# A change to a kernel

A Trainium2 kernel in raw Bass. Each change is traced through the code before it is run; then its result is given, and at the end why.

## The inputs

From the reference program:

~~~python
D_MODEL = 1024
BATCH = 1
SEQ = 256
DEPTH = 2
ROPE_THETA = 10000.0
MLA_HEADS = 8
MLA_NOPE_DIM = 64
MLA_ROPE_DIM = 32
MLA_V_DIM = 64
MLA_Q_RANK = 768
MLA_KV_RANK = 256
Q_BLOCK = 128
NSA_HEADS = 8
NSA_GROUPS = 2
NSA_HEADS_PER_GROUP = NSA_HEADS // NSA_GROUPS
NSA_HEAD_DIM = 64
CMP_BLOCK = 32
CMP_STRIDE = 16
CMP_HIDDEN = 2 * NSA_HEAD_DIM
SEL_BLOCK = 64
SEL_TOPN = 16
WINDOW = 512
NSA_Q_CHUNK = 64
FORCE_SCORE = 1e9
PEER_HEADS = 8
PEER_KEY_DIM = 128
PEER_N_KEYS = 128
PEER_N_EXPERTS = PEER_N_KEYS * PEER_N_KEYS
PEER_TOPK = 16
PEER_TOKEN_CHUNK = 128
DEEPNORM_ALPHA = (2 * DEPTH) ** 0.25
DEEPNORM_BETA = (8 * DEPTH) ** -0.25
LN_EPS = 1e-5
RMS_EPS = 1e-6
NEG_BIG = -1e30
MLA_MIX = MLA_HEADS * MLA_V_DIM
NSA_MIX = NSA_HEADS * NSA_HEAD_DIM
IN_WIDTHS = (MLA_Q_RANK, MLA_KV_RANK, MLA_ROPE_DIM, NSA_MIX,
             6 * NSA_GROUPS * NSA_HEAD_DIM, 3 * NSA_HEADS, 2 * D_MODEL)
IN_WIDTH = sum(IN_WIDTHS)
kernel_name = "hybrid_mla_nsa_peer_deepnorm"
~~~

The reference program's inputs, by name, type and shape:

~~~text
x: float32 [1, 256, 1024]
positions: int32 [1, 256]
ln_in_g: float32 [1024]
ln_in_b: float32 [1024]
w_in: float32 [2, 1024, 4408]
mla_q_norm: float32 [2, 768]
mla_w_uq: float32 [2, 768, 768]
mla_kv_norm: float32 [2, 256]
mla_w_ukv: float32 [2, 256, 1024]
nsa_cmp_k_pe: float32 [2, 32, 64]
nsa_cmp_k_w1: float32 [2, 2048, 128]
nsa_cmp_k_w2: float32 [2, 128, 64]
nsa_cmp_v_pe: float32 [2, 32, 64]
nsa_cmp_v_w1: float32 [2, 2048, 128]
nsa_cmp_v_w2: float32 [2, 128, 64]
w_branch_mla: float32 [2, 512, 1024]
w_branch_nsa: float32 [2, 512, 1024]
w_out: float32 [2, 1024, 1024]
ln1_g: float32 [2, 1024]
ln1_b: float32 [2, 1024]
peer_w_query: float32 [2, 1024, 1024]
peer_sub_keys: float32 [2, 8, 2, 128, 64]
peer_u: float32 [2, 16384, 1024]
peer_v: float32 [2, 16384, 1024]
ln2_g: float32 [2, 1024]
ln2_b: float32 [2, 1024]
~~~

## The kernel

This version passes the check below. Parts that the changes do not touch are left out, as marked.

~~~python
from contextlib import ExitStack
import numpy as np
import concourse.bass as bass
from concourse import mybir
F32 = mybir.dt.float32
F32R = mybir.dt.float32r
I32 = mybir.dt.int32
U32 = mybir.dt.uint32
BF16 = mybir.dt.bfloat16
ALU = mybir.AluOpType
ACT = mybir.ActivationFunctionType
AX = mybir.AxisListType
P = 128
SEQ, D, DEPTH = 256, 1024, 2
TT = SEQ // P
DK = D // P
HEADS = 8
NOPE, ROPE, VDIM = 64, 32, 64
QKD = NOPE + ROPE
Q_RANK, KV_RANK = 768, 256
HD = 64
GROUPS = 2
CMP_BLOCK, CMP_STRIDE = 32, 16
NCMP = (SEQ - CMP_BLOCK) // CMP_STRIDE + 1
NKEYS, TOPK = 128, 16
ALPHA = (2 * DEPTH) ** 0.25
LN_EPS, RMS_EPS, NEG = 1e-5, 1e-6, -1e30
MLA_SCALE, NSA_SCALE = QKD ** -0.5, HD ** -0.5
LOWEST = -3.0e38
TWO_PI = 2 * np.pi
PI_A = 6.28125
PI_B = np.round((TWO_PI - PI_A) * 2.0 ** 20) / 2.0 ** 20
PI_C = float(np.float32(TWO_PI - PI_A - PI_B))
ROUND = 12582912.0
C_KR = Q_RANK + KV_RANK
C_NQ = C_KR + ROPE
C_KV = C_NQ + HEADS * HD
C_NG = C_KV + 6 * GROUPS * HD
C_MG = C_NG + 3 * HEADS
GW = GROUPS * HD
COLS_A = [(C_NQ, 512), (C_KV, GW), (C_KV + 2 * GW, GW), (C_KV + 4 * GW, GW), (C_KV + 5 * GW, GW)]
ROT = HEADS + 3 * GROUPS
COLS_B = [(C_KV + GW, GW), (C_KV + 3 * GW, GW), (C_KR, ROPE), (C_NG, 3 * HEADS)]
WB = 2 * GW + ROPE + 3 * HEADS
SLOTS = 4
N_LAT, N_UQ, N_UKV, N_B, N_A, N_MG, N_BR, N_OUT, N_PQ = 8, 6, 2, 4, 8, 16, 8, 8, 8
MG_EARLY = 2
T_LAT = 0
T_UQ = T_LAT + N_LAT
T_B = T_UQ + N_UQ
T_UKV = T_B + N_B
T_MG = T_UKV + N_UKV
T_A = T_MG + MG_EARLY
T_MG2 = T_A + N_A
T_BR = T_MG2 + N_MG - MG_EARLY
MG_TILE = [T_MG + c for c in range(MG_EARLY)] + [T_MG2 + c for c in range(N_MG - MG_EARLY)]
T_OUT = T_BR + N_BR
T_PQ = T_OUT + N_OUT
FRONT = T_PQ + N_PQ
T_U = FRONT
T_V = T_U + NKEYS
NT = T_V + NKEYS
TURNS = NT // SLOTS
AHEAD = 3
assert NT % SLOTS == 0 and FRONT % SLOTS == 0
A_LAT, A_RMS, A_B, A_HID, A_KCVC, A_CS, A_ATT, A_BR, A_PQ, A_SCR, A_U, A_G = (
    0, 8, 10, 17, 19, 20, 24, 40, 48, 56, 64, 192)
ATT_ORDER = "F0 F1 O0 F2 O1 F3 O2 F4 F5 O3 F6 F7 O4 O5 O6 O7".split()
O_USE = [A_ATT + ATT_ORDER.index(f"O{k}") for k in range(8)]
MG_USE = [12, 13, 14, 15, 16, 18, 22, 23] + [A_ATT + ATT_ORDER.index(f"F{k}") for k in range(8)]
NACC = 256
R_RMS, R_HID, R_KCVC, R_CS, R_O, R_SCR, R_G = 0, 2, 3, 4, 6, 14, 22
NREADY = R_G + SEQ // 4
NG = SEQ // 4
HOTS = 4
X_XT, X_Q, X_K, X_NQ, X_KT, X_CD, X_PC, X_AT, X_XT2, X_PK = 0, 4, 8, 12, 16, 18, 20, 24, 42, 46
NTR = 48
W_UQ, W_UKV, W_A, W_OUT, W_V = range(5)
NWIDE = 5
R_LAT, R_LN1, R_LN2 = TT, TT + 1, 2 * TT + 1
OPEN = 1
UNITS = [("mla", 0), ("mla", 1), ("sel", 0), ("win", 0), ("sel", 1), ("win", 1)]
NU = len(UNITS) * TT
O_OF = [0, 1, 2, 2, 3, 3]
def unit(u):
    tt, i = divmod(u, len(UNITS))
    kind, hg = UNITS[i]
    tr = [X_AT + u] if tt == 0 else [X_AT + 6 + 2 * (u - 6), X_AT + 7 + 2 * (u - 6)]
    return kind, hg, tt, tt * 4 + O_OF[i], tr
class Steps:
    def __init__(self, eng, sem, base, per_pass, apart=None):
        self.eng, self.sem, self.base, self.per_pass, self.n = eng, sem, base, per_pass, 0
        self.apart = apart
    def link(self, ins):
        ins.then_inc(self.sem, 1)
        self.n += 1
        self.eng.wait_ge(self.sem, self.base + self.n)
        if self.apart is not None:
            self.eng.sem_inc(self.apart, 1)
    def mark(self, ins):
        ins.then_inc(self.sem, 1)
        self.n += 1
    def settle(self):
        self.eng.wait_ge(self.sem, self.base + self.n)
        if self.apart is not None:
            self.eng.sem_inc(self.apart, 1)
    def end(self):
        assert self.n == self.per_pass, (self.n, self.per_pass)
def build(nc, t, out):
    with ExitStack() as ctx:
        def sem(name):
            return ctx.enter_context(nc.semaphore(name))
        base = 16512
        def at(name, shape, dt, offset):
            return nc.alloc_sbuf_tensor_at(name, shape, dt, offset=base + offset)
        K = 1024
        big = at("big", [P, NKEYS, SEQ], F32, 0)
# ... lines 118 to 140 left out
        w1 = at("w1", [P, 2, 16, P], F32, 0)
        gates = at("gates", [P, 16, SEQ], F32, 88 * K)
        sq = at("sq", [P, 8, SEQ], F32, 104 * K)
        sc = at("sc", [P, 2, 4, SEQ], F32, 104 * K)
        pT = at("pT", [P, 2, 2, 512], F32, 112 * K)
        pcT = at("pcT", [16, HEADS, SEQ], F32, 120 * K)
        S0 = NKEYS - 16
        o = 128 * K
        xs = at("xs", [P, TT, D], F32, o)
        xT_hi = at("xT_hi", [P, DK, SEQ], F32R, o + 8 * K)
        xT_lo = at("xT_lo", [P, DK, SEQ], F32R, o + 16 * K)
        hot_i = at("hot_i", [P, HOTS, 4, P], F32, o + 8 * K)
        hot_j = at("hot_j", [P, HOTS, 4, P], F32, o + 16 * K)
        w_hi = at("w_hi", [P, SLOTS, SEQ], F32R, o + 16 * K)
        w_lo = at("w_lo", [P, SLOTS, SEQ], F32R, o + 20 * K)
        raw = at("raw", [P, SLOTS, 1024], F32, o + 24 * K)
        lo = at("lo", [P, SLOTS, 1024], F32R, o + 24 * K)
        hi = at("hi", [P, SLOTS, 1024], F32R, o + 40 * K)
        o += 56 * K
        where = [o]
        def small(name, shape, dt=F32):
            size = int(np.prod(shape[1:])) * (2 if dt == BF16 else 4)
            got = at(name, shape, dt, where[0])
            where[0] += (size + 31) // 32 * 32
            assert base + where[0] <= 229344
            return got
# ... lines 167 to 184 left out
        picksT = small("picksT", [P, 3, SEQ])
# ... lines 186 to 211 left out
        w2 = small("w2", [P, 2, HD])
        hid = small("hid", [P, 2, GROUPS * NCMP])
        kc = small("kc", [HD, GROUPS * NCMP])
        vc = small("vc", [16, GROUPS, HD])
        pos_i = small("pos_i", [P, TT], I32)
        pos_f = small("pos_f", [P, TT])
        freq = small("freq", [P, 48])
        ang = at("ang", [P, 4, TT, 48], F32, 0)
        warm = small("warm", [P, 2])
        acc = ctx.enter_context(nc.psum_tensor("acc", [P, 2, 512], F32))
        tr = ctx.enter_context(nc.psum_tensor("tr", [P, 2, 512], F32))
        wide = ctx.enter_context(nc.psum_tensor("wide", [P, TT, 1024], F32))
        loaded = [sem(f"loaded{s}") for s in range(SLOTS)]
        hi_done = sem("hi_done")
        lo_done = sem("lo_done")
        slot_free = [sem(f"slot_free{s}") for s in range(SLOTS)]
        acc_ready = sem("acc_ready")
        acc_read = [sem("acc_read0"), sem("acc_read1")]
        tr_ready = sem("tr_ready")
# ... lines 231 to 273 left out
        hot_i_odd = sem("hot_i_odd")
        hot_j_ready = sem("hot_j_ready")
        w_hi_done = sem("w_hi_done")
        w_lo_done = sem("w_lo_done")
        dve_step = sem("dve_step")
        route_step = sem("route_step")
        ln_step = sem("ln_step")
        pool_step = sem("pool_step")
        warm_step = sem("warm_step")
        stored = sem("stored")
        apart = sem("apart")
        block = ctx.enter_context(nc.Block())
        @block.sync
        def _(sp):
            for free in slot_free:
                sp.sem_inc(free, OPEN)
            sp.dma_start(pos_i[:], t["positions"]).then_inc(pos_loaded, 16)
            sp.dma_start(freq[:], t["freq"].partition_broadcast(P)).then_inc(pos_loaded, 16)
            for tt in range(TT):
                sp.dma_start(xs[:, tt], t["x"][:, tt]).then_inc(x_loaded[tt], 16)
            def load(l, src, first, turns):
                with sp.Fori(0, turns) as q:
                    for s in range(SLOTS):
                        turn = l * TURNS + (q + first // SLOTS)
                        sp.wait_ge(slot_free[s], OPEN + turn)
                        sp.dma_start(raw[:, s], src[l, q * SLOTS + s]).then_inc(loaded[s], 16)
            with sp.Fori(0, DEPTH) as l:
# ... lines 301 to 307 left out
        def _(pool):
            pst = Steps(pool, pool_step, 0, 10)
            def ln_load(i):
                for r in range(2):
                    pool.dma_start(ln_par[:, r], t["ln"][i, r].partition_broadcast(P)).then_inc(ln_loaded, 16)
# ... lines 313 to 327 left out
            def rsqrt(n, a, b):
                pool.wait_ge(var_ready, n + 1)
                nc.gpsimd.tensor_tensor(rstd[:, a:b], var[:, a:b], neg_half[:, a:b], ALU.pow).then_inc(rstd_ready, 1)
            for tt in range(TT):
                rsqrt(tt, tt, tt + 1)
            with pool.Fori(0, DEPTH) as l:
                pool.wait_ge(slot_free[SLOTS - 1], OPEN + l * TURNS)
                pool.dma_start(lat_g[:], t["lat_g"][l]).then_inc(small_loaded, 16)
                pool.dma_start(pe[:], t["cmp_pe"][l]).then_inc(small_loaded, 16)
                pool.dma_start(w2[:], t["cmp_w2"][l]).then_inc(small_loaded, 16)
                rsqrt(5 * l + R_LAT, 0, 2 * TT)
                pool.wait_ge(slot_free[(T_MG - 1) % SLOTS], OPEN + l * TURNS + (T_MG - 1) // SLOTS + 1)
                pool.dma_start(w1[:], t["cmp_w1"][l]).then_inc(w1_loaded, 16)
                pool.wait_ge(tr_ready, l * NTR + X_NQ)
# ... lines 342 to 353 left out
        def _(act):
            def split_hi(l, q, s):
                act.wait_ge(loaded[s], (l * TURNS + q + 1) * 16)
                nc.scalar.activation(hi[:, s], raw[:, s], ACT.Identity).then_inc(hi_done, 1)
            def tile_step(l, n):
                split_hi(l, (n + AHEAD) // SLOTS, (n + AHEAD) % SLOTS)
            def tile_used(l, q, s):
                act.wait_ge(slot_free[s], OPEN + l * TURNS + q + 1)
            def tr_copy(l, i, dst, src):
                act.wait_ge(tr_ready, l * NTR + i + 1)
                nc.scalar.activation(dst, src, ACT.Identity).then_inc(tr_read[i % 2], 1)
            def warm_up(func, n):
                nc.scalar.activation(warm[:, 1:2], warm[:, 0:1], func).then_inc(warm_step, 1)
                act.wait_ge(warm_step, n)
            act.wait_ge(consts_ready, 1)
            nc.scalar.activation(ident_r[:], ident[:], ACT.Identity).then_inc(masks_ready, 1)
# ... lines 370 to 373 left out
            with act.Fori(0, DEPTH) as l:
# ... lines 375 to 377 left out
                def transposed_hi(first, hi_first, dst):
                    for g in range(4):
                        act.wait_ge(tr_ready, l * NTR + first + g + 1)
                        nc.scalar.activation(dst(g), tr[:, (first + g) % 2].rearrange("p (c t) -> p c t", c=4),
                                             ACT.Identity).then_inc(tr_hi, 1)
                def xT_part(g):
                    tt, cg = divmod(g, 2)
                    return xT_hi[:, 4 * cg:4 * cg + 4, tt * P:(tt + 1) * P]
# ... lines 386 to 402 left out
                def gate_copy(c, split=True):
                    n, use = MG_TILE[c], MG_USE[c]
                    tile_used(l, n // SLOTS, n % SLOTS)
                    nc.scalar.activation(gates[:, c], acc[:, use % 2, :SEQ], ACT.Identity).then_inc(acc_read[use % 2], 1)
                    if split:
                        tile_step(l, n)
# ... lines 409 to 414 left out
                def heads_copy(i, part, width, bank, scale=1.0):
                    act.wait_ge(tr_ready, l * NTR + i + 1)
                    nc.scalar.activation(part, tr[:width, bank].rearrange("p (h t) -> p h t", h=4), ACT.Identity,
                                         scale=scale).then_inc(tr_read[bank], 1)
# ... lines 419 to 427 left out
                gate_copy(4)
                act.wait_ge(acc_ready, l * NREADY + R_HID + 1)
                nc.scalar.activation(hid[:], acc[:, A_HID % 2, :2 * GROUPS * NCMP].rearrange("p (c n) -> p c n", c=2),
                                     ACT.Gelu).then_inc(acc_read[A_HID % 2], 1)
                gate_copy(5)
                for tt in range(TT):
                    act.wait_ge(cmp_shifted, l * TT + tt + 1)
                    nc.scalar.activation(cs[:, tt, :, :NCMP], cs[:, tt, :, :NCMP], ACT.Exp).then_inc(cmp_exp, 1)
                gate_copy(6)
# ... lines 437 to 441 left out
                def copy_o(oi):
                    act.wait_ge(acc_ready, l * NREADY + R_O + oi + 1)
                    tt, i = divmod(oi, 4)
                    bank = O_USE[oi] % 2
                    nc.scalar.activation(oT_hi[:, i // 2, 2 * (i % 2):2 * (i % 2) + 2, tt * P:(tt + 1) * P],
                                         acc[:, bank, :256].rearrange("p (c t) -> p c t", c=2), ACT.Identity).then_inc(o_hi, 1)
                def copy_pT(u):
                    for kb, i in enumerate(unit(u)[4]):
                        if i % 2 == 0:
                            tr_copy(l, i, pT[:, u % 2, kb], tr[:, 0])
                def exp_scores(u):
                    tt = unit(u)[2]
                    if u >= 2:
                        act.wait_ge(tr_ready, l * NTR + unit(u - 2)[4][-1] + 1)
                    act.wait_ge(max_ready, l * NU + u + 1)
                    for h in range(4):
                        ins = nc.scalar.activation(sc[:, u % 2, h, :(tt + 1) * P],
                                                   wide[:, u % 2, 256 * h:256 * h + (tt + 1) * P],
                                                   ACT.Exp, bias=negmax[:, u % 2, h:h + 1],
                                                   accum_out=sums[:, u % 2, h:h + 1])
                    ins.then_inc(exp_ready, 1)
# ... lines 463 to 474 left out
                for b in range(2):
                    act.wait_ge(acc_read[b], OPEN + l * (NACC // 2) + A_BR // 2)
                g2 = gates[:].rearrange("p (b c) t -> p b c t", b=2)
                for q in range(4):
                    nc.scalar.activation(g2[:, :, 2 * q:2 * q + 2], g2[:, :, 2 * q:2 * q + 2],
                                         ACT.Sigmoid).then_inc(gates_ready, 1)
                for q in range(4):
                    for e in range(2):
                        tile_step(l, T_BR + 2 * q + e)
                    act.wait_ge(mix_sum, l * 4 + q + 1)
                    nc.scalar.activation(xT_hi[:, 2 * q:2 * q + 2], mix[:, q % 2, 0].rearrange("p (f t) -> p f t", f=2),
                                         ACT.Identity).then_inc(mix_hi, 1)
                for n in range(T_OUT, T_PQ):
                    tile_step(l, n)
                transposed_hi(X_XT2, 4, xT_part)
                warm_up(ACT.Gelu, l * 2 + 2)
                with act.Fori(0, N_PQ // SLOTS) as i:
                    for e in range(SLOTS):
                        tile_used(l, (i + (T_PQ + e) // SLOTS), (T_PQ + e) % SLOTS)
                        nc.scalar.activation(pqT[:, i * SLOTS + e], acc[:, e % 2, :SEQ],
                                             ACT.Identity).then_inc(acc_read[e % 2], 1)
                        split_hi(l, (i + (T_PQ + e + AHEAD) // SLOTS), (T_PQ + e + AHEAD) % SLOTS)
                for i in range(8):
                    c, p = divmod(i, 2)
                    act.wait_ge(acc_ready, l * NREADY + R_SCR + i + 1)
                    nc.scalar.activation(big[:, S0 + 4 * c:S0 + 4 * c + 4, p * P:(p + 1) * P],
                                         acc[:, p].rearrange("p (u n) -> p u n", u=4),
                                         ACT.Identity).then_inc(acc_read[p], 1)
                def gelu_tile(i, e):
                    n = T_U + e
                    tile_used(l, (i * 2 + n // SLOTS), n % SLOTS)
                    nc.scalar.activation(big[:, i * 8 + e], acc[:, e % 2, :SEQ], ACT.Gelu).then_inc(acc_read[e % 2], 1)
                def after_gelu(i, e):
                    n = T_U + e + AHEAD
                    split_hi(l, (i * 2 + n // SLOTS), n % SLOTS)
                with act.Fori(0, NKEYS // 8 - 1) as i:
                    for e in range(8):
                        gelu_tile(i, e)
                        after_gelu(i, e)
                for e in range(8):
                    gelu_tile(NKEYS // 8 - 1, e)
                    if e < 7:
                        after_gelu(NKEYS // 8 - 1, e)
                act.wait_ge(best_ready, l + 1)
                nc.scalar.activation(picks[:, 2], picks[:, 2], ACT.Exp).then_inc(gate_exp, 1)
                after_gelu(NKEYS // 8 - 1, 7)
                def distances(i, e):
                    act.wait_ge(acc_ready, l * NREADY + (R_G + 1 - HOTS) + (i * HOTS + e))
                    for r in range(4):
                        tok = i * (4 * HOTS) + (4 * e + r)
                        ins = nc.scalar.activation(hot_i[:, e % HOTS, r], iota[:], ACT.Abs,
                                                   bias=picksT[:, 0, bass.ds(tok, 1)], scale=-1.0)
                    ins.then_inc(distance_done, 1)
                def one_hot(i, e):
                    if e % 2 == 1:
                        return
                    act.wait_ge(distance_done, l * NG + (i * HOTS + (e + 1)))
                    nc.scalar.activation(hot_i[:, e], hot_i[:, e], ACT.Relu, bias=ones[:, 0:1],
                                         scale=-1.0).then_inc(hot_i_ready, 1)
                act.wait_ge(tr_read[X_PK % 2], OPEN + l * (NTR // 2) + NTR // 2)
                distances(0, 0)
                with act.Fori(0, NG // HOTS - 1) as i:
# ... lines 537 to 543 left out
                def split_w_hi(j, s):
                    nc.scalar.activation(w_hi[:, s], big[:, j], ACT.Identity).then_inc(w_hi_done, 1)
                for b in range(2):
                    act.wait_ge(acc_read[b], OPEN + l * (NACC // 2) + NACC // 2)
                for j in range(AHEAD):
                    split_w_hi(j, j)
# ... lines 550 to 557 left out
        def _(dve):
            def split_lo(l, q, s):
                dve.wait_ge(hi_done, l * NT + q * SLOTS + s + 1)
                nc.vector.tensor_tensor(lo[:, s], raw[:, s], hi[:, s].bitcast(F32), ALU.subtract).then_inc(lo_done, 1)
            def tile_step(l, n):
                split_lo(l, (n + AHEAD) // SLOTS, (n + AHEAD) % SLOTS)
            def tile_used(l, q, s):
                dve.wait_ge(slot_free[s], OPEN + l * TURNS + q + 1)
            def tr_copy(l, i, dst, src):
                dve.wait_ge(tr_ready, l * NTR + i + 1)
                nc.vector.tensor_copy(dst, src).then_inc(tr_read[i % 2], 1)
            def statistics(tt, chain):
                for c in range(2):
                    chain.link(nc.vector.bn_stats(stats[:, tt, c], xs[:, tt, 512 * c:512 * c + 512]))
                dve.sem_inc(apart, 1)
                chain.link(nc.vector.bn_aggr(mv[:, tt], stats[:, tt].rearrange("p c s -> p (c s)")))
            def normalise(tt, nth, loads, chain, meanwhile=None):
                nc.vector.tensor_scalar(var[:, tt:tt + 1], mv[:, tt, 1:2], LN_EPS, None, ALU.add).then_inc(var_ready, 1)
                dve.wait_ge(ln_loaded, loads)
                chain.link(nc.vector.scalar_tensor_tensor(out=xs[:, tt], in0=xs[:, tt], scalar=mv[:, tt, 0:1],
                                                          in1=ln_par[:, 0], op0=ALU.subtract, op1=ALU.mult))
                if meanwhile is not None:
                    meanwhile()
                dve.wait_ge(rstd_ready, nth + 1)
                nc.vector.scalar_tensor_tensor(out=xs[:, tt], in0=xs[:, tt], scalar=rstd[:, tt:tt + 1],
                                               in1=ln_par[:, 1], op0=ALU.mult, op1=ALU.add).then_inc(x_ready, 1)
            dve.sem_inc(mixed_ready, OPEN)
            tab = Steps(dve, tables_step, 0, 19)
# ... lines 586 to 597 left out
            tab.link(nc.vector.scalar_tensor_tensor(out=ang[:, 1], in0=ang[:, 0], scalar=-1.0, in1=ang[:, 0],
                                                    op0=ALU.mult, op1=ALU.max))
            nc.vector.tensor_scalar(ang[:, 1], ang[:, 1], -1.0, float(np.pi / 2), ALU.mult, ALU.add).then_inc(angles_ready, 1)
            chain = Steps(dve, ln_step, 0, TT * 4)
            for tt in range(TT):
# ... lines 603 to 621 left out
            with dve.Fori(0, DEPTH) as l:
                st = Steps(dve, dve_step, l * DVE_STEPS, DVE_STEPS)
                split_lo(l, 0, 0)
                def transposed_lo(first, hi_first, dst_hi, dst_lo):
                    for g in range(4):
                        dve.wait_ge(tr_hi, l * 8 + hi_first + g + 1)
                        nc.vector.tensor_tensor(dst_lo(g), tr[:, (first + g) % 2].rearrange("p (c t) -> p c t", c=4),
                                                dst_hi(g).bitcast(F32), ALU.subtract).then_inc(tr_read[(first + g) % 2], 1)
                def x_part(part):
                    def f(g):
                        tt, cg = divmod(g, 2)
                        return part[:, 4 * cg:4 * cg + 4, tt * P:(tt + 1) * P]
                    return f
                def rotate(dst, src, cos, sin, heads, width, tmp_a, tmp_b, release=None):
                    h = width // 2
                    a = tmp_a[:, :heads * width].rearrange("p (h d) -> p h d", d=width)
                    b = tmp_b[:, :heads * width].rearrange("p (h d) -> p h d", d=width)
                    full = [P, heads, width]
                    half = [P, heads, h]
                    st.link(nc.vector.tensor_tensor(a, src, cos.unsqueeze(1).broadcast_to(full), ALU.mult))
                    st.link(nc.vector.tensor_tensor(b[:, :, :h], src[:, :, h:], sin[:, :h].unsqueeze(1).broadcast_to(half), ALU.mult))
                    st.link(nc.vector.tensor_tensor(b[:, :, h:], src[:, :, :h], sin[:, h:].unsqueeze(1).broadcast_to(half), ALU.mult))
                    if release is not None:
                        release()
                    return nc.vector.tensor_tensor(dst, a, b, ALU.add)
# ... lines 647 to 707 left out
                    def release():
                        nc.vector.tensor_copy(v_win[:, tt], wide[:, tt, ROT * HD:]).then_inc(wide_read[tt], 1)
# ... lines 710 to 769 left out
                def largest(u):
                    keys_n = (unit(u)[2] + 1) * P
                    dve.wait_ge(wide_ready, l * NU + u + 1)
                    nc.vector.tensor_reduce(negmax[:, u % 2], wide[:, u % 2].rearrange("p (h k) -> p h k", h=4)[:, :, :keys_n],
                                            AX.X, ALU.max, negate=True).then_inc(max_ready, 1)
                def weights_out(u):
                    kind, hg, tt, oi, trs = unit(u)
                    dve.wait_ge(exp_ready, l * NU + u + 1)
                    st.link(nc.vector.reciprocal(recip[:, u % 2], sums[:, u % 2]))
                    if kind != "mla":
                        g = ngate[:, tt].rearrange("p (h b) -> p h b", b=3)[:, 4 * hg:4 * hg + 4, 1 if kind == "sel" else 2]
                        st.link(nc.vector.tensor_tensor(recip[:, u % 2], recip[:, u % 2], g, ALU.mult))
                    for h in range(4):
                        s = sc[:, u % 2, h, :(tt + 1) * P]
                        ins = nc.vector.tensor_scalar(s, s, recip[:, u % 2, h:h + 1], None, ALU.mult)
                    ins.then_inc(p_ready, 1)
                def copy_pT(u):
                    for kb, i in enumerate(unit(u)[4]):
                        if i % 2 == 1:
                            tr_copy(l, i, pT[:, u % 2, kb], tr[:, 1])
                def output_lo(oi):
                    tt, i = divmod(oi, 4)
                    bank = O_USE[oi] % 2
                    dve.wait_ge(o_hi, l * 8 + oi + 1)
                    part = (slice(None), i // 2, slice(2 * (i % 2), 2 * (i % 2) + 2), slice(tt * P, (tt + 1) * P))
                    nc.vector.tensor_tensor(oT_lo[part], acc[:, bank, :256].rearrange("p (c t) -> p c t", c=2),
                                            oT_hi[part].bitcast(F32), ALU.subtract).then_inc(acc_read[bank], 1)
# ... lines 797 to 809 left out
                def mixed_lo(q):
                    dve.wait_ge(mix_hi, l * 4 + q + 1)
                    nc.vector.tensor_tensor(xT_lo[:, 2 * q:2 * q + 2], mix[:, q % 2, 0].rearrange("p (f t) -> p f t", f=2),
                                            xT_hi[:, 2 * q:2 * q + 2].bitcast(F32), ALU.subtract).then_inc(mixed_ready, 1)
                for q in range(4):
                    for e in range(2):
# ... lines 816 to 826 left out
                    for e in range(2):
                        dve.wait_ge(acc_read[e], OPEN + l * (NACC // 2) + A_BR // 2 + q + 1)
                    nc.vector.tensor_tensor(mix[:, q % 2, 0], mix[:, q % 2, 0], mix[:, q % 2, 1], ALU.add).then_inc(mix_sum, 1)
                tile_step(l, T_OUT)
                mixed_lo(3)
                for n in range(T_OUT + 1, T_PQ - AHEAD):
                    tile_step(l, n)
                def add_and_norm(nth, last_tile, use, request, loads, meanwhile=None):
                    for tt in range(TT):
                        if tt == 0:
                            dve.wait_ge(half_ready, l * 2 + nth + 1)
                        else:
                            tile_used(l, last_tile // SLOTS, last_tile % SLOTS)
                        nc.vector.scalar_tensor_tensor(out=xs[:, tt], in0=xs[:, tt], scalar=ALPHA, in1=wide[:, tt],
                                                       op0=ALU.mult, op1=ALU.add).then_inc(wide_read[tt], 1)
                        dve.wait_ge(wide_read[tt], OPEN + l * NWIDE + use + 1)
                        statistics(tt, st)
                        normalise(tt, 5 * l + request + tt, loads, st, meanwhile if tt == TT - 1 else None)
# ... lines 845 to 851 left out
                for b in range(2):
                    dve.wait_ge(acc_read[b], OPEN + l * (NACC // 2) + A_U // 2)
                dve.sem_inc(apart, 1)
                def route(i, splits):
                    rt = Steps(dve, route_step, (l * 16 + i) * ROUTE_STEPS, ROUTE_STEPS, apart)
                    kk = [P, TOPK, TOPK]
                    k2 = [P, 2, TOPK, TOPK]
                    unit_places = picks[:, 0:2].rearrange("p a t (h k) -> p a (t h) k", k=TOPK)[:, :, i]
                    unit_gates = picks[:, 2].rearrange("p t (h k) -> p (t h) k", k=TOPK)[:, i]
                    stages = [
                        [lambda: nc.vector.tensor_copy(r_s[:].rearrange("p a n -> p (a n)"), big[:, i + S0])],
                        [lambda p=p: nc.vector.max(r_v[:, p, 0:8], r_s[:, p]) for p in range(2)],
                        [lambda p=p: nc.vector.match_replace(r_s2[:, p], r_v[:, p, 0:8], r_s[:, p], LOWEST) for p in range(2)]
                        + [lambda p=p: nc.vector.max_index(r_i[:, p, 0:8], r_v[:, p, 0:8], r_s[:, p]) for p in range(2)],
                        [lambda p=p: nc.vector.max(r_v[:, p, 8:16], r_s2[:, p]) for p in range(2)],
                        [lambda: nc.vector.tensor_tensor(
                            r_c[:].rearrange("p (a b) -> p a b", a=TOPK), r_v[:, 0].unsqueeze(2).broadcast_to(kk),
                            r_v[:, 1].unsqueeze(1).broadcast_to(kk), ALU.add)]
                        + [lambda p=p: nc.vector.max_index(r_i[:, p, 8:16], r_v[:, p, 8:16], r_s2[:, p]) for p in range(2)],
                        [lambda: nc.vector.max(r_best[:, 0:8], r_c[:]), lambda: nc.vector.tensor_copy(r_if[:], r_i[:])],
                        [lambda: nc.vector.match_replace(r_c2[:], r_best[:, 0:8], r_c[:], LOWEST),
                         lambda: nc.vector.max_index(r_pos[:, 0:8], r_best[:, 0:8], r_c[:])],
                        [lambda: nc.vector.max(r_best[:, 8:16], r_c2[:])],
                        [lambda: nc.vector.max_index(r_pos[:, 8:16], r_best[:, 8:16], r_c2[:]),
                         lambda: nc.vector.tensor_scalar(unit_gates, r_best[:], r_best[:, 0:1], None, ALU.subtract)],
                        [lambda: nc.vector.tensor_scalar(r_ab[:, 0], r_pos[:], 4, None, ALU.logical_shift_right),
                         lambda: nc.vector.tensor_scalar(r_ab[:, 1], r_pos[:], 15, None, ALU.bitwise_and)],
                        [lambda: nc.vector.tensor_copy(r_abf[:], r_ab[:])],
                        [lambda: nc.vector.tensor_tensor(
                            r_eq[:], r_abf[:].unsqueeze(3).broadcast_to(k2),
                            iota[:, :TOPK].unsqueeze(1).unsqueeze(1).broadcast_to(k2), ALU.is_equal)],
                        [lambda: nc.vector.tensor_tensor(
                            r_eq[:], r_eq[:], r_if[:].unsqueeze(2).broadcast_to(k2), ALU.mult)],
                        [lambda: nc.vector.tensor_reduce(unit_places, r_eq[:], AX.X, ALU.add)],
                    ]
                    assert sum(map(len, stages)) == ROUTE_STEPS
                    split_after = [round((len(stages) - 1) * (e + 0.5) / 8) for e in range(8)]
                    for g, stage in enumerate(stages):
                        for ins in stage:
                            rt.mark(ins())
                        for e in range(splits):
                            if split_after[e] == g:
                                after_route(i, e)
                        rt.settle()
                    rt.end()
                def after_route(i, e):
                    n = T_U + e + AHEAD
                    split_lo(l, (i * 2 + n // SLOTS), n % SLOTS)
                with dve.Fori(0, NKEYS // 8 - 1) as i:
                    route(i, 8)
                route(NKEYS // 8 - 1, 8 - AHEAD)
                nc.vector.tensor_copy(gsum[:, 0:1], gsum[:, 0:1]).then_inc(best_ready, 1)
                nc.vector.tensor_copy(places_b[:], picks[:, 1]).then_inc(whole_ready, 1)
                tr_copy(l, X_PK, picksT[:, 0:2], tr[:, X_PK % 2].rearrange("p (k t) -> p k t", k=2))
                after_route(NKEYS // 8 - 1, 5)
                dve.wait_ge(gate_exp, l + 1)
                g = picks[:, 2].rearrange("p t (h k) -> p (t h) k", k=TOPK)
                st.link(nc.vector.tensor_reduce(gsum[:], g, AX.X, ALU.add))
                st.link(nc.vector.reciprocal(gsum[:], gsum[:]))
                nc.vector.tensor_tensor(g, g, gsum[:].unsqueeze(2).broadcast_to([P, TT * HEADS, TOPK]),
                                        ALU.mult).then_inc(picks_ready, 1)
                after_route(NKEYS // 8 - 1, 6)
                tr_copy(l, X_PK + 1, picksT[:, 2], tr[:, (X_PK + 1) % 2, :SEQ])
                for b in range(2):
                    dve.wait_ge(tr_read[b], OPEN + l * (NTR // 2) + NTR // 2)
                dve.sem_inc(apart, 1)
                def gated_rows(i, e):
                    dve.wait_ge(acc_ready, l * NREADY + (R_G + 1 - HOTS) + (i * HOTS + e))
                    dve.wait_ge(apart_j_ready, l * NG + (i * HOTS + (e + 1)))
                    nc.vector.scalar_tensor_tensor(
                        out=hot_j[:, e % HOTS], in0=wide[:, e % HOTS // 2, 512 * (e % 2):512 * (e % 2) + 512].rearrange("p (t j) -> p t j", t=4),
                        scalar=0.0, in1=picksT[:, 2, bass.ds(i * (4 * HOTS) + 4 * e, 4)].unsqueeze(2).broadcast_to([P, 4, P]),
                        op0=ALU.is_equal, op1=ALU.mult).then_inc(hot_j_ready, 1)
                def one_hot(i, e):
                    dve.wait_ge(distance_done, l * NG + (i * HOTS + (e + 1)))
                    nc.vector.tensor_scalar(hot_i[:, e], hot_i[:, e], 0.0, None, ALU.is_equal).then_inc(hot_i_odd, 1)
                def gate_gelu(i, e):
                    dve.wait_ge(acc_ready, l * NREADY + R_G + 1 + (i * HOTS + e))
                    part = big[:, :, bass.ds(i * (4 * HOTS) + 4 * e, 4)].rearrange("p j t -> p t j")
                    nc.vector.tensor_tensor(part, acc[:, e % 2].rearrange("p (t j) -> p t j", t=4), part,
                                            ALU.mult).then_inc(acc_read[e % 2], 1)
                gated_rows(0, 0)
                after_route(NKEYS // 8 - 1, 7)
                gated_rows(0, 1)
                with dve.Fori(0, NG // HOTS - 1) as i:
                    for e in range(HOTS):
                        gated_rows(i, e + 2)
                        if e % 2 == 0:
                            one_hot(i, e + 1)
                        gate_gelu(i, e)
                for e in range(HOTS):
                    if e + 2 < HOTS:
                        gated_rows(NG // HOTS - 1, e + 2)
                    if e % 2 == 0:
                        one_hot(NG // HOTS - 1, e + 1)
                    gate_gelu(NG // HOTS - 1, e)
                def split_w_lo(nth, j, s):
                    dve.wait_ge(w_hi_done, l * NKEYS + nth + 1)
                    nc.vector.tensor_tensor(w_lo[:, s], big[:, j], w_hi[:, s].bitcast(F32), ALU.subtract).then_inc(w_lo_done, 1)
                for b in range(2):
                    dve.wait_ge(acc_read[b], OPEN + l * (NACC // 2) + NACC // 2)
                for j in range(AHEAD):
                    split_w_lo(j, j, j)
# ... lines 955 to 965 left out
        def _(pe_):
            mm = nc.tensor.matmul
            def tile_ready(l, q, s):
                pe_.wait_ge(lo_done, l * NT + q * SLOTS + s + 1)
            def acc_free(l, use):
                pe_.wait_ge(acc_read[use % 2], OPEN + l * (NACC // 2) + use // 2)
            def tr_free(l, use):
                pe_.wait_ge(tr_read[use % 2], OPEN + l * (NTR // 2) + use // 2)
            def wide_free(l, use):
                for tt in range(TT):
                    pe_.wait_ge(wide_read[tt], OPEN + l * NWIDE + use)
            def columns_tile(s, xh, xl, bank):
                for k in range(DK):
                    c = slice(k * P, (k + 1) * P)
                    dst = acc[:, bank, :SEQ]
                    mm(dst, lo[:, s, c], xh[:, k], start=k == 0, stop=False)
                    mm(dst, hi[:, s, c], xl[:, k], start=False, stop=False)
                    ins = mm(dst, hi[:, s, c], xh[:, k], start=False, stop=k == DK - 1)
                ins.then_inc(slot_free[s], 1)
            def rows_tile(s, ah, al, first, last, width, offsets, tts=range(TT)):
                for tt in tts:
                    tok = slice(tt * P, (tt + 1) * P)
                    for k, (a, w) in enumerate(((al, hi), (ah, lo), (ah, hi))):
                        for h, off in enumerate(offsets):
                            ins = mm(wide[:, tt, 512 * h:512 * h + width], a[:, tok], w[:, s, off:off + width],
                                     start=first and k == 0, stop=last and k == 2)
                if TT - 1 in tts:
                    ins.then_inc(slot_free[s], 1)
                elif last:
                    ins.then_inc(half_ready, 1)
# ... lines 996 to 999 left out
            with pe_.Fori(0, DEPTH) as l:
                def transpose_x(first, nth):
                    for g in range(4):
                        tt, cg = divmod(g, 2)
                        pe_.wait_ge(x_ready, nth + tt + 1)
                        tr_free(l, first + g)
                        for c in range(4):
                            ins = nc.tensor.transpose(tr[:, (first + g) % 2, c * P:(c + 1) * P],
                                                      xs[:, tt, (4 * cg + c) * P:(4 * cg + c + 1) * P], ident[:])
                        ins.then_inc(tr_ready, 1)
                def xT_written(first):
                    for b in range(2):
                        pe_.wait_ge(tr_read[b], OPEN + l * (NTR // 2) + first // 2 + 2)
# ... lines 1013 to 1027 left out
                def latent_ready(c):
                    pe_.wait_ge(acc_read[c % 2], OPEN + l * (NACC // 2) + (A_LAT + c) // 2 + 1)
                wide_free(l, W_UQ)
                for c in range(N_UQ):
# ... lines 1032 to 1037 left out
                for q in range(N_B):
# ... lines 1039 to 1041 left out
                    for kk in range(2):
                        k = 2 * q + kk
                        c = slice(kk * WB, (kk + 1) * WB)
                        for tt in range(TT):
# ... lines 1046 to 1049 left out
                            ins = mm(dst, xT_hi[:, k, tok], hi[:, s, c], start=False, stop=k == DK - 1)
                    ins.then_inc(slot_free[s], 1)
                wide_free(l, W_UKV)
                for c in range(N_UKV):
# ... lines 1054 to 1057 left out
                def gate_tile(c):
                    n = MG_TILE[c]
                    acc_free(l, MG_USE[c])
                    tile_ready(l, n // SLOTS, n % SLOTS)
                    columns_tile(n % SLOTS, xT_hi, xT_lo, MG_USE[c] % 2)
# ... lines 1063 to 1069 left out
                def transpose_heads(use, sources, rows):
                    tr_free(l, use)
                    pe_.sem_inc(apart, 1)
                    for j, src in enumerate(sources):
                        ins = nc.tensor.transpose(tr[:rows, use % 2, j * P:(j + 1) * P], src, ident[:])
                    ins.then_inc(tr_ready, 1)
# ... lines 1076 to 1143 left out
                def transpose_p(u):
                    kind, hg, tt, oi, trs = unit(u)
                    pe_.wait_ge(p_ready, l * NU + u + 1)
                    for kb, use in enumerate(trs):
                        transpose_heads(use, [sc[:, u % 2, h, kb * P:(kb + 1) * P] for h in range(4)], P)
# ... lines 1149 to 1154 left out
                    def out(h):
                        return acc[(h % 2) * HD:(h % 2) * HD + HD, bank, (h // 2) * P:(h // 2 + 1) * P]
                    def pairs(x):
                        return [x[:, par::2] for par in range(2)]
# ... lines 1159 to 1191 left out
                for b in range(2):
                    pe_.wait_ge(acc_read[b], OPEN + l * (NACC // 2) + A_BR // 2)
                for c in range(N_BR):
                    n = T_BR + c
# ... lines 1196 to 1198 left out
                    for f in range(2):
                        for k in range(4):
# ... lines 1201 to 1204 left out
                            ins = mm(dst, hi[:, s, w], oT_hi[:, c % 2, k], start=False, stop=k == 3)
                    ins.then_inc(slot_free[s], 1)
                wide_free(l, W_OUT)
                for k in range(N_OUT - SLOTS):
# ... lines 1209 to 1221 left out
                with pe_.Fori(0, N_PQ // SLOTS) as i:
                    for e in range(SLOTS):
                        s, q = (T_PQ + e) % SLOTS, (T_PQ + e) // SLOTS
                        pe_.wait_ge(acc_read[e % 2], OPEN + l * (NACC // 2) + (i * 2 + (A_PQ + e) // 2))
                        tile_ready(l, (i + q), s)
                        columns_tile(s, xT_hi, xT_lo, e % 2)
                pe_.wait_ge(keys_loaded, l * 16 + 16)
                for b in range(2):
                    pe_.wait_ge(acc_read[b], OPEN + l * (NACC // 2) + A_SCR // 2)
                for c in range(4):
                    for p in range(2):
# ... lines 1233 to 1235 left out
                            tt, h = divmod(4 * c + r, HEADS)
                            ins = mm(acc[:, p, r * P:(r + 1) * P], pqT[rows, h, tt * P:(tt + 1) * P], keys[rows, h],
                                     start=True, stop=True)
                        ins.then_inc(acc_ready, 1)
                with pe_.Fori(0, NKEYS // 8) as i:
                    for e in range(8):
                        s, q = (T_U + e) % SLOTS, (T_U + e) // SLOTS
                        pe_.wait_ge(acc_read[e % 2], OPEN + l * (NACC // 2) + (i * 4 + (A_U + e) // 2))
                        tile_ready(l, (i * 2 + q), s)
                        columns_tile(s, xT_hi, xT_lo, e % 2)
                pe_.wait_ge(best_ready, l + 1)
                transpose_heads(X_PK, [picks[:, a, tt] for a in range(2) for tt in range(TT)], P)
                pe_.wait_ge(picks_ready, l + 1)
                transpose_heads(X_PK + 1, [picks[:, 2, tt] for tt in range(TT)], P)
                pe_.wait_ge(whole_ready, 3 + l + 1)
                for b in range(TT):
                    pe_.wait_ge(wide_read[b], OPEN + l * NWIDE + W_V)
                def apart_j(tt, i, e):
                    dst = wide[:, e // 2, 512 * (e % 2):512 * (e % 2) + 512].rearrange("p (t j) -> p t j", t=4)
                    mm(dst, places_b[:, tt], ident_b[:, bass.ds(i * (4 * HOTS) + 4 * e, 4)].unsqueeze(2).broadcast_to([P, 4, P]),
                       start=True, stop=False)
                    mm(dst, ones_b[0:1], minus_iota[0:1].unsqueeze(1).broadcast_to([1, 4, P]),
                       start=False, stop=True).then_inc(apart_j_ready, 1)
                def gates_of(i, e):
                    pe_.wait_ge(acc_read[e % 2], OPEN + l * (NACC // 2) + (i * 2 + (A_G + e) // 2))
                    if e % 2 == 0:
                        pe_.wait_ge(hot_i_ready, l * (NG // 2) + (i * 2 + (e // 2 + 1)))
                    else:
                        pe_.wait_ge(hot_i_odd, l * (NG // 2) + (i * 2 + (e // 2 + 1)))
                    pe_.wait_ge(hot_j_ready, l * NG + (i * HOTS + (e + 1)))
                    for r in range(4):
                        ins = mm(acc[:, e % 2, r * P:(r + 1) * P], hot_i[:, e, r], hot_j[:, e, r], start=True, stop=True)
                    ins.then_inc(acc_ready, 1)
                def step(i, nxt):
                    for e in range(HOTS):
                        gates_of(i, e)
                        if nxt is not None:
                            apart_j(*nxt, e)
# ... lines 1274 to 1284 left out
                def v_tile(i, e, first, last, tts=range(TT)):
                    s, q = (T_V + e) % SLOTS, (T_V + e) // SLOTS
                    pe_.wait_ge(w_lo_done, l * NKEYS + (i * SLOTS + (e + 1)))
                    tile_ready(l, (i + q), s)
                    rows_tile(s, w_hi[:, s], w_lo[:, s], first, last, 512, (0, 512), tts)
# ... lines 1290 to 1297 left out
DVE_STEPS = 74
ROUTE_STEPS = 25
def lay_out(a):
    L = DEPTH
    w_in = a["w_in"]
    def columns(w, first, width=P):
        part = w[:, first:first + width]
        return part.reshape(-1, P, width).transpose(1, 0, 2).reshape(P, -1)
# ... lines 1306 to 1329 left out
    def odd_even(x, width):
        return x.reshape(L, 16, 2, HD, width).transpose(0, 2, 3, 1, 4).reshape(L, P, 16, width)
# ... lines 1332 to 1348 left out
def kernel(**inputs):
    import concourse.bacc as bacc
    from concourse.bass_utils import run_bass_kernel_spmd
    arrays = lay_out({k: np.asarray(v) for k, v in inputs.items()})
    nc = bacc.Bacc("TRN2", target_bir_lowering=False, num_devices=1)
    t = {k: nc.dram_tensor(f"in_{k}", v.shape, mybir.dt.from_np(v.dtype), kind="ExternalInput").ap()
         for k, v in arrays.items()}
    out = nc.dram_tensor("out_0", (P, TT, D), F32, kind="ExternalOutput").ap()
    build(nc, t, out)
    r = run_bass_kernel_spmd(nc, [{f"in_{k}": v for k, v in arrays.items()}], core_ids=[0])
    return r.results[0]["out_0"].transpose(1, 0, 2).reshape(1, SEQ, D)
~~~

## The check

Each version is built for the chip and then run in the instruction-level simulator with its race detector on. The run must end, and the outputs must be finite and agree with the reference within bounds. A version can fail by a data race, a semaphore race, a deadlock, NaN or inf, wrong values, a read of memory that it has not written, or a refusal by the build. The simulator fills memory that was never written with NaN and refuses most reads of bytes that still belong to an earlier tile.

## Change 1, to the kernel above

~~~diff
--- before.py
+++ after.py
@@ -147,6 +147,7 @@
         S0 = NKEYS - 16
         o = 128 * K
         xs = at("xs", [P, TT, D], F32, o)
+        xT = at("xT", [P, 2, DK, SEQ], F32R, o + 8 * K)
         xT_hi = at("xT_hi", [P, DK, SEQ], F32R, o + 8 * K)
         xT_lo = at("xT_lo", [P, DK, SEQ], F32R, o + 16 * K)
         hot_i = at("hot_i", [P, HOTS, 4, P], F32, o + 8 * K)
@@ -218,6 +219,7 @@
         freq = small("freq", [P, 48])
         ang = at("ang", [P, 4, TT, 48], F32, 0)
         warm = small("warm", [P, 2])
+        cross = picksT[:, 0:2]
         acc = ctx.enter_context(nc.psum_tensor("acc", [P, 2, 512], F32))
         tr = ctx.enter_context(nc.psum_tensor("tr", [P, 2, 512], F32))
         wide = ctx.enter_context(nc.psum_tensor("wide", [P, TT, 1024], F32))
@@ -280,6 +282,8 @@
         ln_step = sem("ln_step")
         pool_step = sem("pool_step")
         warm_step = sem("warm_step")
+        cross_ready = sem("cross_ready")
+        gelu_done = sem("gelu_done")
         stored = sem("stored")
         apart = sem("apart")
         block = ctx.enter_context(nc.Block())
@@ -500,21 +504,26 @@
                     nc.scalar.activation(big[:, S0 + 4 * c:S0 + 4 * c + 4, p * P:(p + 1) * P],
                                          acc[:, p].rearrange("p (u n) -> p u n", u=4),
                                          ACT.Identity).then_inc(acc_read[p], 1)
-                def gelu_tile(i, e):
+                def cross_copy(i, e):
                     n = T_U + e
                     tile_used(l, (i * 2 + n // SLOTS), n % SLOTS)
-                    nc.scalar.activation(big[:, i * 8 + e], acc[:, e % 2, :SEQ], ACT.Gelu).then_inc(acc_read[e % 2], 1)
+                    nc.scalar.activation(cross[:, e % 2], acc[:, e % 2, SEQ:], ACT.Identity).then_inc(cross_ready, 1)
+                def gelu(i, e):
+                    act.wait_ge(acc_read[e % 2], OPEN + l * (NACC // 2) + (i * 4 + ((A_U + e) // 2 + 1)))
+                    nc.scalar.activation(big[:, i * 8 + e], big[:, i * 8 + e], ACT.Gelu).then_inc(gelu_done, 1)
                 def after_gelu(i, e):
                     n = T_U + e + AHEAD
                     split_hi(l, (i * 2 + n // SLOTS), n % SLOTS)
                 with act.Fori(0, NKEYS // 8 - 1) as i:
                     for e in range(8):
-                        gelu_tile(i, e)
+                        cross_copy(i, e)
                         after_gelu(i, e)
+                        gelu(i, e)
                 for e in range(8):
-                    gelu_tile(NKEYS // 8 - 1, e)
+                    cross_copy(NKEYS // 8 - 1, e)
                     if e < 7:
                         after_gelu(NKEYS // 8 - 1, e)
+                    gelu(NKEYS // 8 - 1, e)
                 act.wait_ge(best_ready, l + 1)
                 nc.scalar.activation(picks[:, 2], picks[:, 2], ACT.Exp).then_inc(gate_exp, 1)
                 after_gelu(NKEYS // 8 - 1, 7)
@@ -894,23 +903,32 @@
                                 after_route(i, e)
                         rt.settle()
                     rt.end()
-                def after_route(i, e):
+                def sum_tile(i, e):
+                    dve.wait_ge(cross_ready, l * NKEYS + (i * 8 + (e + 1)))
+                    nc.vector.tensor_tensor(big[:, i * 8 + e], acc[:, e % 2, :SEQ], cross[:, e % 2],
+                                            ALU.add).then_inc(acc_read[e % 2], 1)
+                def next_lo(i, e):
                     n = T_U + e + AHEAD
                     split_lo(l, (i * 2 + n // SLOTS), n % SLOTS)
+                def after_route(i, e):
+                    sum_tile(i, e)
+                    next_lo(i, e)
                 with dve.Fori(0, NKEYS // 8 - 1) as i:
                     route(i, 8)
                 route(NKEYS // 8 - 1, 8 - AHEAD)
                 nc.vector.tensor_copy(gsum[:, 0:1], gsum[:, 0:1]).then_inc(best_ready, 1)
                 nc.vector.tensor_copy(places_b[:], picks[:, 1]).then_inc(whole_ready, 1)
+                after_route(NKEYS // 8 - 1, 5)
+                for e in range(6, 8):
+                    sum_tile(NKEYS // 8 - 1, e)
                 tr_copy(l, X_PK, picksT[:, 0:2], tr[:, X_PK % 2].rearrange("p (k t) -> p k t", k=2))
-                after_route(NKEYS // 8 - 1, 5)
                 dve.wait_ge(gate_exp, l + 1)
                 g = picks[:, 2].rearrange("p t (h k) -> p (t h) k", k=TOPK)
                 st.link(nc.vector.tensor_reduce(gsum[:], g, AX.X, ALU.add))
                 st.link(nc.vector.reciprocal(gsum[:], gsum[:]))
                 nc.vector.tensor_tensor(g, g, gsum[:].unsqueeze(2).broadcast_to([P, TT * HEADS, TOPK]),
                                         ALU.mult).then_inc(picks_ready, 1)
-                after_route(NKEYS // 8 - 1, 6)
+                next_lo(NKEYS // 8 - 1, 6)
                 tr_copy(l, X_PK + 1, picksT[:, 2], tr[:, (X_PK + 1) % 2, :SEQ])
                 for b in range(2):
                     dve.wait_ge(tr_read[b], OPEN + l * (NTR // 2) + NTR // 2)
@@ -931,8 +949,9 @@
                     nc.vector.tensor_tensor(part, acc[:, e % 2].rearrange("p (t j) -> p t j", t=4), part,
                                             ALU.mult).then_inc(acc_read[e % 2], 1)
                 gated_rows(0, 0)
-                after_route(NKEYS // 8 - 1, 7)
+                next_lo(NKEYS // 8 - 1, 7)
                 gated_rows(0, 1)
+                dve.wait_ge(gelu_done, l * NKEYS + NKEYS)
                 with dve.Fori(0, NG // HOTS - 1) as i:
                     for e in range(HOTS):
                         gated_rows(i, e + 2)
@@ -981,6 +1000,12 @@
                     mm(dst, lo[:, s, c], xh[:, k], start=k == 0, stop=False)
                     mm(dst, hi[:, s, c], xl[:, k], start=False, stop=False)
                     ins = mm(dst, hi[:, s, c], xh[:, k], start=False, stop=k == DK - 1)
+                ins.then_inc(slot_free[s], 1)
+            def expert_tile(s, bank):
+                for k in range(DK):
+                    c = slice(k * P, (k + 1) * P)
+                    mm(acc[:, bank].rearrange("p (a t) -> p a t", a=2), hi[:, s, c], xT[:, :, k], start=k == 0, stop=False)
+                    ins = mm(acc[:, bank, SEQ:], lo[:, s, c], xT[:, 0, k], start=False, stop=k == DK - 1)
                 ins.then_inc(slot_free[s], 1)
             def rows_tile(s, ah, al, first, last, width, offsets, tts=range(TT)):
                 for tt in tts:
@@ -1242,7 +1267,7 @@
                         s, q = (T_U + e) % SLOTS, (T_U + e) // SLOTS
                         pe_.wait_ge(acc_read[e % 2], OPEN + l * (NACC // 2) + (i * 4 + (A_U + e) // 2))
                         tile_ready(l, (i * 2 + q), s)
-                        columns_tile(s, xT_hi, xT_lo, e % 2)
+                        expert_tile(s, e % 2)
                 pe_.wait_ge(best_ready, l + 1)
                 transpose_heads(X_PK, [picks[:, a, tt] for a in range(2) for tt in range(TT)], P)
                 pe_.wait_ge(picks_ready, l + 1)
~~~

### Trace

1. Hunks in order.
- `xT` [P,2,DK,SEQ] F32R at o+8K, 16 KiB: aliases `xT_hi` (8K..16K) and `xT_lo` (16K..24K).
- `cross = picksT[:, 0:2]`, [P,2,256] fp32.
- Semaphores `cross_ready`, `gelu_done`.
- ACT: `gelu_tile` becomes `cross_copy` (acc[:, bank, 256:] to `cross`) and `gelu` (in place on `big`, waits `acc_read`).
- DVE: `sum_tile` writes `big[:, i*8+e]`, increments `acc_read`; tail reordered, sums 125..127 before the `X_PK` copy; wait on `gelu_done`.
- PE: `expert_tile`, two matmuls per k, used in the T_U loop.

2. Matmul. `xT[:, :, k]` is [P,2,256] with step 2048 elements; output 512 fp32, one bank. At k=0 the first matmul has start, clears the bank and writes all 512 columns: hi·xhi left, hi·xlo right. The second adds lo·xhi to columns 256..511, bits set. One group, one start; the Trainium skill, PSUM, says a later matmul without the flag adds where the bit is set. Left plus right gives the three old terms. Bytes: `xT[:,0]` = o+8K = `xT_hi`, `xT[:,1]` = o+16K = `xT_lo`, written under those names by `transposed_hi(X_XT2...)` and `transposed_lo`; no instruction writes under the name `xT`. These are raw fixed-address tensors, and `lo` over `raw`, `w_hi` over `xT_lo` overlap too; whether a read under a new name is refused is not shown in the printed lines. Left open.

3. Counts. Tile n = i*8+e. `acc_read[n%2]` gets one increment per tile as before, now from DVE. PE waits OPEN+l*128+32+n//2; the sum of n makes 32+n//2+1, exactly what `gelu` waits for: n=0 waits 34 at l=0, n=127 waits 1+96=97. `cross_ready` and `gelu_done` each reach 128 per layer, matching `l*NKEYS`. `tensor_tensor` has one PSUM input, legal.

4. Bank and `cross` ordering. PE write, `slot_free`, ACT read of right half, `cross_ready`, DVE read of left half, `acc_read`, PE tile n+2. Serial per bank. `cross[:, n%2]` overwritten at n+2 after `tile_used`, which follows PE's wait on the sum of n. First layer-1 write to `picksT`: earlier DVE reads finish long before through the V stage.

5. Deadlock in steady state. ACT: copy(n), split_hi(n+3), gelu(n). DVE: sum(n), split_lo(n+3). PE tile n needs lo(n), issued after sum(n-3), and sum(n-2). split_hi(n+3) needs the load into slot of n-1, freed by PE n-1. Prologue splits 0..2 come from the PQ stage. No cycle.

6. Tail. PE runs tiles to 127 before `best_ready`. Tile 127 needs sum(125): DVE issues it after the `best_ready` copy, without waiting on the transposes. lo(127) was issued with e=4. `after_route(15,5)`: sum(125), split_lo(128) needs hi(128), ACT after copy(125). Then sum(126), sum(127) need copies 126, 127; ACT between them: gelu(125), copy(126), hi(129), gelu(126), copy(127). All met. Then `tr_copy(X_PK)`. next_lo(6) needs hi(129); next_lo(7) needs hi(130), issued after the `gate_exp` Exp. lo order remains 128,129,130. No cycle.

7. `tr_copy(X_PK)` writes `picksT[:, 0:2]` right after sum(126), sum(127) read `cross` on DVE. Its only wait is `tr_ready`. PE's transposes come after tile 127, which waited on sum(125) only. So sums 126 and 127 reading `cross` against this DVE write are ordered by the queue only; same-engine write after read. The ACT writes to `cross` are covered by `cross_ready` 128. The Trainium skill, VectorE, warns of same-engine read after write; for write after read it does not say. Possible finding.

8. `big` aliasing. S0 = 112: scores live in `big[:, 112..127]`. `route(i)` first stage reads `big[:, i+112]`. `sum_tile` writes `big[:, i*8+e]`. Overlap for i=14: writes 112..119, while route 14 reads 126, routes 0..7 read 112..119 earlier, settled. For i=15: writes 120..127; route 15 reads 127 in stage 0, settled by `rt.settle()` before sum(127). Columns 120..126 were read by routes 8..14. split_after = round(13*(e+0.5)/8) = 1,2,4,6,7,9,11,12, all after stage 0 settle. ACT's score writes are covered by `dve.wait_ge(acc_read[b], ... A_U // 2)`. Closed.

9. `gelu` in place: waits on the sum's own increment. Readers: `gate_gelu` after `gelu_done` 128; ACT `split_w_hi` after `acc_read` 128 from `gate_gelu`. Closed. `distances` reads `picksT[:,0]` after `tr_read`.

10. Can `acc_read` waits be met by another increment? Each parity is incremented in DVE order; the sum of n+2 needs copy(n+2), which ACT issues after gelu(n)'s wait. Unambiguous. Two waiters: PE waits 32+n//2 for n+2 the same value. Fine. `cross_ready` increments come from ACT in order.

11. `hot_i`/`hot_j` overwrite `xT` bytes: `distances` and `gated_rows` follow `tr_read`/`tr_ready` of transposes issued after tile 127; ACT also waited `slot_free` of tile 127. Unchanged ordering.

12. `best_ready` rides a DVE copy after the settled route; unchanged. The ACT Exp on `picks[:,2]` is in place, and PE's first transposes read `picks[:,0:2]`; unchanged.

13. Back to step 7 with neighbours. Sequence on DVE: sum(126) reads cross[0]; wait; sum(127) reads cross[1]; wait `tr_ready`; copy writes both. No wait on `acc_read` 97 stands between. Elsewhere the code links same-engine pairs with `st.link`, including in `normalise`, and waits `wide_read` before `statistics`, but those are mostly read after write. In `rotate`, and `mix` add with its `acc_read` waits, likewise. Write-after-read pairs on one queue such as `r_s` copy in the next route are settled as well. In time: PE reaches `best_ready` after tile 127 and transposes at once, so `tr_ready` is likely up by the time sum(127) issues, and the copy issues directly behind it. No semaphore chain connects the sum's completion to the copy: `acc_read` from sum(127) is waited on by ACT gelu(127) and PE `gates_of` later, neither before the copy. The pair is certain on every schedule to lack an edge.

14. Weighing. Counts, PSUM flags and waits close; no deadlock. Two open points: the read under the new name `xT` (met first, but resting on unseen behaviour, the bytes being written), and the unlinked DVE write of `picksT[:, 0:2]` over `cross` just read by `sum_tile`, in layer 0's tail. The second rests on printed lines, in a kernel that links its same-engine hazards throughout. The forecast is a data race, with a pass quite possible if same-engine write after read counts as ordered.

Verdict before the run: it fails with a data race (chance of passing: 40 in 100).

### Result

The version read memory that it had not written, or went out of bounds.

~~~text
RuntimeError: Attempt to read data for sbuf tensor xT_80 (id: 37) accessed memory that's potentially conflicting with
  - xT_hi_81 (line 115, 
~~~

## Trying a fix

Step 2 left this point open. The message says that a read through `xT_80`, id 37, meets bytes that conflict with `xT_hi_81`; line 115 stands in the `xT_hi_81` entry, and the text is cut after it. `xT` starts at o + 8K and is 2*8*256*4 = 16 KiB long, so it covers `xT_hi` (8K to 16K) and `xT_lo` (16K to 24K). `transposed_hi` and `transposed_lo` fill those bytes as two other allocations, and nothing writes `xT`. The first matmul of `expert_tile` then reads `xT[:, :, k]`. The added `at("xT", ...)` line set this off. One allocation must own both halves. Making `xT_hi` and `xT_lo` views of `xT` mends every writer at once and keeps the joint operand. `cross` is already a view of `picksT`.

~~~diff
--- before.py
+++ after.py
@@ -149,6 +149,6 @@
         xs = at("xs", [P, TT, D], F32, o)
         xT = at("xT", [P, 2, DK, SEQ], F32R, o + 8 * K)
-        xT_hi = at("xT_hi", [P, DK, SEQ], F32R, o + 8 * K)
-        xT_lo = at("xT_lo", [P, DK, SEQ], F32R, o + 16 * K)
+        xT_hi = xT[:, 0]
+        xT_lo = xT[:, 1]
         hot_i = at("hot_i", [P, HOTS, 4, P], F32, o + 8 * K)
         hot_j = at("hot_j", [P, HOTS, 4, P], F32, o + 16 * K)
~~~

Addresses, shapes and counts stay the same; each half is now written and read as `xT`, so the refused read finds its own bytes. `hot_i`, `hot_j`, `w_hi` and `w_lo` still overlap, but each layer rewrites `xT` before reading it. A left-out line that needs a tensor rather than a view could break the build. The larger risk is step 7: `tr_copy` of `X_PK` overwrites `cross` after `sum_tile` with queue order alone. A pass is somewhat likelier than not. Chance of passing: 66 in 100.

The patched version failed with a data race.

~~~text
RaceCondition: Single-core race (core 0)
WRITE(picksT_106) without proper synchronization with prior op READ(picksT_106) which is DVE instruction #983, but this WRITE is only synchronized with DVE instructions through #982.
Prior Instruction I-3163 : DVE TensorTensor wait:S[cross_ready]>=R[DVE_tmp_3160] out=[dt.float32@big_49_set+32512:[[32768, 128], [1, 256]]] in=[dt.float32@acc_set+512:[[1024, 128], [1, 256]], dt.float32@picksT_106_set+256:[[768, 128], [1, 256]]] op=AluOpType.add  update:S[acc_read1]++1
Current Instruction I-3167 : DVE TensorCopy wait:S[tr_ready]>=R[DVE_tmp_3164] out=[dt.float32@picksT_106_set:[[768, 128], [1, 512]]] in=[dt.float32@tr_set:[[1024, 128], [1, 512]]]  update:S[tr_read0]++1
~~~

### A second try, on top of the first

The first fault is gone: the read through `xT` is accepted, and the second fault it hid, that of step 7, now shows. The prior read is DVE instruction #983, I-3163: `sum_tile` of tile 127, reading `picksT` at +256, which is `cross[:, 1]`, and incrementing `acc_read1`. The writer I-3167 is `tr_copy` of `X_PK` over all 512 columns, ordered only through #982. Tile 126 is covered, since ACT passes `gelu(126)` before the copy of tile 127 that `cross_ready` counts; tile 127 has no such follower. The moved `tr_copy` waits only on `tr_ready`. A repair must wait for that sum's own increment: bank 1 then stands at 32 + 63 + 1 = 96, `A_G // 2`, plus `OPEN` and the layer's 128.

~~~diff
--- before.py
+++ after.py
@@ -922,4 +922,5 @@
                 for e in range(6, 8):
                     sum_tile(NKEYS // 8 - 1, e)
+                dve.wait_ge(acc_read[1], OPEN + l * (NACC // 2) + A_G // 2)
                 tr_copy(l, X_PK, picksT[:, 0:2], tr[:, X_PK % 2].rearrange("p (k t) -> p k t", k=2))
                 dve.wait_ge(gate_exp, l + 1)
~~~

The wait counts tile 127's own increment, so the write to `picksT` follows both reads of `cross`. It waits only on DVE work already issued, so it adds no deadlock, and the next increments of `acc_read[1]` come from `gate_gelu`, after it in the same queue. No count or allocation changes. What remains is a race that the first report hid, perhaps over `big`; the traced `gelu_done` and `acc_read` chains make that unlikely. Chance of passing: 84 in 100.

The patched version passed the check.

The pass confirms both repairs: one allocation owns both halves of `xT`, and the wait on `acc_read[1]` orders the copy of `X_PK` behind the last sum. It was run in the simulator, not on a chip. The joint operand is kept. The first patch moves no byte, so it settles only which allocation the check sees as the owner; the wait adds a real order. One bank is enough. The second try's "must wait for that sum's own increment" was too strict: any semaphore chain from the read to the write would do, such as a wait for the last count of `gelu_done`, since `gelu(127)` itself waits for that sum. No other printed place needs the same mend.

## Why change 1 failed

Two rules decide the case. By the check's description, the simulator refuses most reads of bytes that still belong to an earlier tile, and the first message applies this to raw tensors placed over one another. Before the change, PE read each half under the name that had been written. Only the checker objects to this one: offsets and dtype match.

The second rule comes from the race report: queue order on DVE does not order a write after an earlier instruction's read; a semaphore chain from that read has to reach the write, or an explicit drain has to stand between them. Before the change no DVE sum read `picksT[:, 0:2]`, so the copy had no such read ahead of it.

The trace in hindsight. Step 2 found the place, "no instruction writes under the name `xT`", then set it aside: "whether a read under a new name is refused is not shown in the printed lines. Left open." The kernel's lines do not show it, but the description of the check speaks of a read of bytes that still belong to an earlier tile, and the step should have used it. The step also took `lo` over `raw` and `w_hi` over `xT_lo` for like cases; `split_lo` and `split_w_hi` write those names before they are read.

Steps 7 and 13 found a real race, which the first patch uncovered, but step 7 counted one sum too many. Sum 126 is ordered: `gelu(126)` waits for it, ACT then issues the copy of tile 127, and DVE waits for that copy. Sum 127 alone was open.

Step 14 granted that the read is "met first" yet ranked it as "unseen behaviour" below the race, so the verdict named the second fault instead of the first. Step 3's "32+n//2+1" omits `OPEN`, though its 34 and 97 are right.

To carry over. When a change adds a fixed-address tensor over bytes that other tensors already cover, find the instruction that writes those bytes under the new name, after the last write under another name and before the first read. If there is none, the simulator refuses most such reads, and this ranks above any fault later in the run. Then give each buffer that is put to a second use a semaphore chain from its last read to the next write, between two compute instructions of one engine too (there an explicit drain also serves); the chain may run through another engine, as it does for sum 126.
